# A change to a kernel

A Trainium2 kernel in Tile for eight cores. Each change is traced through the code before it is run; then its result is given, and at the end why.

## The inputs

From the reference program:

~~~python
D_MODEL = 1024
BATCH = 1
SEQ = 256
DEPTH = 2
DEC_BATCH = 1
DEC_SEQ = 512
PAST_LEN = 128
N_MIXERS = 2
N_A_LAYERS = (DEPTH + 1) // 2
N_B_LAYERS = DEPTH // 2
HEAD_DIM = 64
ROPE_THETA = 10000.0
RMS_EPS = 1e-6
BLOCK = 128
A_HEADS = D_MODEL // HEAD_DIM
A_KV_HEADS = A_HEADS // 4
A_GROUP = A_HEADS // A_KV_HEADS
A_Q_DIM = A_HEADS * HEAD_DIM
A_KV_DIM = A_KV_HEADS * HEAD_DIM
A_IN_DIM = A_Q_DIM + 2 * A_KV_DIM
WINDOW = 128
A_SPAN = BLOCK + 2 * WINDOW
B_HEADS = D_MODEL // (2 * HEAD_DIM)
B_QK_DIM = B_HEADS * 2 * HEAD_DIM
B_V_DIM = B_HEADS * 2 * HEAD_DIM
B_IN_DIM = 2 * B_QK_DIM + B_V_DIM
D_FF = int(math.ceil(8 * D_MODEL / 3 / 256) * 256)
kernel_name = "hybrid_swa_sink_diffattn_encoder"
_drawn_inputs = setup_float32
def setup_float32(seed: int = 0) -> dict:
    key = jax.random.key(0)
    ks = jax.random.split(key, 20)
    f32 = jnp.float32
    def w(k, shape, fan_in):
        return jax.random.normal(k, shape, f32) * (fan_in ** -0.5)
    def gain(k, shape):
        return 1.0 + 0.05 * jax.random.normal(k, shape, f32)
    return {
        "x_prompt": jax.random.normal(ks[0], (BATCH, SEQ, D_MODEL), f32),
        "x_sample": jax.random.normal(ks[1], (DEC_BATCH, DEC_SEQ, D_MODEL), f32),
        "norm_mix_pre": gain(ks[2], (DEPTH, D_MODEL)),
        "norm_mix_post": gain(ks[3], (DEPTH, D_MODEL)),
        "norm_ffn_pre": gain(ks[4], (DEPTH, D_MODEL)),
        "norm_ffn_post": gain(ks[5], (DEPTH, D_MODEL)),
        "a_w_in": w(ks[6], (N_A_LAYERS, D_MODEL, A_IN_DIM), D_MODEL),
        "a_w_o": w(ks[7], (N_A_LAYERS, A_Q_DIM, D_MODEL), A_Q_DIM),
        "a_sinks": jax.random.normal(ks[8], (N_A_LAYERS, A_HEADS), f32),
        "b_w_in": w(ks[9], (N_B_LAYERS, D_MODEL, B_IN_DIM), D_MODEL),
        "b_w_o": w(ks[10], (N_B_LAYERS, B_V_DIM, D_MODEL), B_V_DIM),
        "b_lambda_q1": 0.1 * jax.random.normal(ks[11], (N_B_LAYERS, HEAD_DIM), f32),
        "b_lambda_k1": 0.1 * jax.random.normal(ks[12], (N_B_LAYERS, HEAD_DIM), f32),
        "b_lambda_q2": 0.1 * jax.random.normal(ks[13], (N_B_LAYERS, HEAD_DIM), f32),
        "b_lambda_k2": 0.1 * jax.random.normal(ks[14], (N_B_LAYERS, HEAD_DIM), f32),
        "b_subln": gain(ks[15], (N_B_LAYERS, 2 * HEAD_DIM)),
        "ffn_w_gate_up": w(ks[16], (DEPTH, D_MODEL, 2 * D_FF), D_MODEL),
        "ffn_w_down": w(ks[17], (DEPTH, D_FF, D_MODEL), D_FF),
    }
def setup_float32(seed=0):
    import zlib
    import numpy as np
    out = dict(_drawn_inputs(seed))
    spreads = {}
    factors = {'a_sinks': 8.0, 'b_lambda_k2': 3.644}
    for name, (base, spread) in spreads.items():
        noise = np.random.default_rng([zlib.crc32(name.encode()), seed]).standard_normal(out[name].shape)
        drawn = base * np.exp(spread * noise) if base else spread * noise
        out[name] = __import__('jax').numpy.asarray(drawn.astype(out[name].dtype))
    for name, factor in factors.items():
        out[name] = (out[name] * factor).astype(out[name].dtype)
    return out
def setup_inputs():
    return {k: jnp.asarray(v).astype(jnp.bfloat16) for k, v in setup_float32(0).items()}
~~~

## The kernel

This version passes the check below.

~~~python
import math
import ml_dtypes
import numpy as np
import concourse.bass as bass
from concourse import mybir
BF = mybir.dt.bfloat16
F32 = mybir.dt.float32
ACT = mybir.ActivationFunctionType
ALU = mybir.AluOpType
AX = mybir.AxisListType
D = 1024
KT = D // 128
FF = 2816
FC = FF // 8
NEG = -1e30
EPS = 1e-6
LAM_INIT = 0.8 - 0.6 * math.exp(-0.3 * 1)
GROUPS = [list(range(8))]
def input_shard_spec():
    return {}
def _consts():
    p = np.arange(128)
    ident = np.eye(128, dtype=np.float32)
    perm = ident.reshape(128, 2, 2, 32)[:, :, ::-1, :].reshape(128, 128)
    ones = np.full((128, 128), 1.0 / D, np.float32)
    ones_h = np.full((128, 128), 1.0 / 128, np.float32)
    mask = np.zeros((128, 3, 128), np.float32)
    mask[:, 0, :] = np.where(p[None, :] >= p[:, None], 0.0, NEG)
    mask[:, 2, :] = np.where(p[None, :] <= p[:, None], 0.0, NEG)
    small = np.concatenate([ident, perm, ones, ones_h, mask.reshape(128, 384)], axis=1)
    inv = 1.0 / (10000.0 ** (np.arange(0, 64, 2, dtype=np.float32) / 64))
    ang = np.arange(512, dtype=np.float32)[None, :] * inv[p % 32][:, None]
    sgn = np.where((p % 64) < 32, -1.0, 1.0)[:, None]
    trig = np.concatenate([np.cos(ang), np.sin(ang) * sgn], axis=1)
    return small.astype(ml_dtypes.bfloat16), trig.astype(ml_dtypes.bfloat16)
class Stream:
    def __init__(self, name, x, n, out):
        self.name, self.x, self.n, self.out = name, x, n, out
        self.t = n // 8
        self.nt = n // 128
def kernel(tc, ins, outs):
    nc = tc.nc
    small_np, trig_np = _consts()
    small_d = nc.inline_tensor(small_np, name="small_consts")
    trig_d = nc.inline_tensor(trig_np, name="trig_consts")
    pid = nc.partition_id()
    from contextlib import ExitStack
    with ExitStack() as es:
        cp = es.enter_context(tc.sbuf_pool(name="cp", bufs=1))
        wp = es.enter_context(tc.sbuf_pool(name="wp", bufs=1))
        ap = es.enter_context(tc.sbuf_pool(name="ap", bufs=1))
        kp = es.enter_context(tc.sbuf_pool(name="kp", bufs=2))
        pm = es.enter_context(tc.psum_pool(name="pm", bufs=3))
        psc = es.enter_context(tc.psum_pool(name="psc", bufs=2))
        ptp = es.enter_context(tc.psum_pool(name="ptp", bufs=1))
        pob = es.enter_context(tc.psum_pool(name="pob", bufs=2))
        nc.scalar.preload_act_table_set("natural_log_exp_and_others")
        P = Stream("p", ins["x_prompt"], 256, outs[0])
        S = Stream("s", ins["x_sample"], 512, outs[1])
        def load_x(X):
            X.xt = []
            for i in range(X.nt):
                t = xall[:, X.x0 + i, :]
                nc.sync.dma_start(out=t, in_=X.x[0, i * 128 : (i + 1) * 128, :])
                X.xt.append(t)
        def load_own(X):
            X.xo = ap.tile([X.t, D], BF, name=f"xo_{X.name}")
            nc.sync.dma_start(out=X.xo[:], in_=X.x[0, bass.ds(pid * X.t, X.t), :])
        P.x0, S.x0 = 0, 2
        xall = wp.tile([128, 6, D], BF, name="xall", tag="wdn")
        load_x(P)
        cs = cp.tile([128, 896], BF, name="cs")
        nc.scalar.dma_start(out=cs[:], in_=small_d[:, :])
        ident, perm = cs[:, 0:128], cs[:, 128:256]
        ones, ones_h = cs[:, 256:384], cs[:, 384:512]
        mask = cs[:, 512:896]
        gl = cp.tile([65, 128], BF, name="gl")
        for a, nm in enumerate(["norm_mix_pre", "norm_mix_post", "norm_ffn_pre", "norm_ffn_post"]):
            nc.gpsimd.dma_start(
                out=gl[a * 16 : (a + 1) * 16, :], in_=ins[nm][:, :].rearrange("l (k p) -> (l k) p", p=128)
            )
        nc.gpsimd.dma_start(out=gl[64:65, :], in_=ins["b_subln"][0:1, :])
        trig = cp.tile([128, 1024], BF, name="trig")
        nc.scalar.dma_start(out=trig[:], in_=trig_d[:, :])
        cos, sin = trig[:, 0:512], trig[:, 512:1024]
        sk_b = cp.tile([128, 2], BF, name="sk_b")
        nc.gpsimd.dma_start(out=sk_b[:], in_=ins["a_sinks"][0, bass.ds(pid * 2, 2)].partition_broadcast(128))
        lam4 = cp.tile([128, 4, 64], BF, name="lam4")
        for a, nm in enumerate(["b_lambda_q1", "b_lambda_k1", "b_lambda_q2", "b_lambda_k2"]):
            nc.gpsimd.dma_start(out=lam4[:, a, :], in_=ins[nm][0, :].partition_broadcast(128))
        wA = wp.tile([128, KT, 320], BF, name="wA")
        awin = ins["a_w_in"][0].rearrange("(k p) c -> p k c", p=128)
        nc.sync.dma_start(out=wA[:, :, 0:128], in_=awin[:, :, bass.ds(pid * 128, 128)])
        kvh = pid // 2
        nc.sync.dma_start(out=wA[:, :, 128:192], in_=awin[:, :, bass.ds(kvh * 64 + 1024, 64)])
        nc.sync.dma_start(out=wA[:, :, 256:320], in_=awin[:, :, bass.ds(kvh * 64 + 1280, 64)])
        nc.gpsimd.tensor_copy(wA[:, :, 192:256], wA[:, :, 128:192])
        load_x(S)
        load_own(P)
        load_own(S)
        wo, wgu, wdn = [None, None], [None, None], [None, None]
        def load_wo(l, src):
            w = wp.tile([128, 8, D], BF, name=f"wo{l}", tag="wo", bufs=2)
            v = src.rearrange("(r p) c -> p r c", p=128)
            for i in range(8):
                nc.sync.dma_start(out=w[:, i, :], in_=v[:, i, :])
            wo[l] = w
        def load_gu(l):
            w = wp.tile([128, KT, 2, FC], BF, name=f"wgu{l}", tag="wgu")
            v = ins["ffn_w_gate_up"][l].rearrange("(k p) c -> p k c", p=128)
            for i in range(4):
                for a in range(2):
                    nc.sync.dma_start(
                        out=w[:, 2 * i : 2 * i + 2, a, :],
                        in_=v[:, 2 * i : 2 * i + 2, bass.ds(pid * FC + a * FF, FC)],
                    )
            wgu[l] = w
        def load_dn(l):
            w = wp.tile([128, 22, D], BF, name=f"wdn{l}", tag="wdn")
            src = ins["ffn_w_down"][l]
            for r in range(8):
                for m in range(2):
                    r0 = r * FC + m * 128
                    nc.sync.dma_start(out=w[:, 2 * r + m, :], in_=src[r0 : r0 + 128, :])
            tail = src.rearrange("(r q) c -> r q c", q=FC)[:, 256:352, :].rearrange("r (i j) c -> r i j c", j=6)
            for r in range(8):
                nc.sync.dma_start(out=w[16 * r : 16 * r + 16, 16:22, :], in_=tail[r])
            wdn[l] = w
        load_wo(0, ins["a_w_o"][0])
        load_gu(0)
        load_dn(0)
        wB = wp.tile([128, KT, 384], BF, name="wB")
        bwin = ins["b_w_in"][0].rearrange("(k p) c -> p k c", p=128)
        for a in range(3):
            nc.sync.dma_start(
                out=wB[:, :, a * 128 : (a + 1) * 128], in_=bwin[:, :, bass.ds(pid * 128 + a * 1024, 128)]
            )
        load_wo(1, ins["b_w_o"][0])
        load_gu(1)
        load_dn(1)
        gps = ptp.tile([128, 65], BF, name="gps", tag="tp")
        nc.tensor.transpose(gps[:, 0:64], gl[0:64, :], ident[0:64, 0:64])
        G = cp.tile([128, 64], F32, name="G")
        nc.vector.tensor_copy(G[:], gps[:, 0:64])
        gsub = cp.tile([128, 1], F32, name="gsub")
        glc = cp.tile([128, 1], BF, name="glc")
        nc.gpsimd.dma_start(out=glc[:], in_=ins["b_subln"][0, :].rearrange("(p o) -> p o", o=1))
        nc.vector.tensor_scalar(gsub[:], glc[:], 1.0 - LAM_INIT, None, ALU.mult)
        sink = cp.tile([128, 2], F32, name="sink")
        nc.vector.tensor_copy(sink[:], sk_b[:])
        epst = cp.tile([128, 1], F32, name="epst")
        nc.vector.memset(epst[:], EPS)
        lsum = cp.tile([128, 2], F32, name="lsum")
        ljunk = cp.tile([128, 64], F32, name="ljunk")
        for a in range(2):
            nc.vector.tensor_tensor_reduce(
                ljunk[:], lam4[:, 2 * a, :], lam4[:, 2 * a + 1, :], 1.0, 0.0, ALU.mult, ALU.add, lsum[:, a : a + 1]
            )
        lexp = cp.tile([128, 2], F32, name="lexp")
        nc.scalar.activation(lexp[:], lsum[:], ACT.Exp)
        neglam = cp.tile([128, 1], F32, name="neglam")
        nc.vector.tensor_tensor(neglam[:], lexp[:, 1:2], lexp[:, 0:1], ALU.subtract)
        nc.vector.tensor_scalar(neglam[:], neglam[:], LAM_INIT, None, ALU.subtract)
        def gcol(a, l, T):
            c = a * 16 + l * 8
            return G[:, c : c + 8].unsqueeze(2).broadcast_to([128, 8, T])
        def mean_rstd(X, sq, T, nm):
            ms = pm.tile([128, T], F32, name=f"ms{X.name}", tag="mm")
            for k in range(KT):
                nc.tensor.matmul(ms[:], lhsT=ones, rhs=sq[:, k, :], start=k == 0, stop=k == KT - 1)
            ln = kp.tile([128, T], F32, name=f"ln{X.name}")
            nc.scalar.activation(ln[:], ms[:], ACT.Ln, bias=epst[:])
            rs = kp.tile([128, T], F32, name=f"rs{X.name}")
            nc.scalar.activation(rs[:], ln[:], ACT.Exp, scale=-0.5)
            return rs
        def pre(X):
            X.hT = ap.tile([128, KT, X.n], BF, name=f"hT{X.name}", tag=f"hA{X.name}", bufs=2)
            ss = cp.tile([128, X.nt], F32, name=f"ss{X.name}")
            rs = cp.tile([128, X.nt], F32, name=f"rs0{X.name}")
            for i in range(X.nt):
                junk = kp.tile([128, D], BF, name="junk", bufs=1)
                nc.scalar.activation(junk[:], X.xt[i], ACT.Square, accum_out=ss[:, i : i + 1])
                nc.scalar.activation(rs[:, i : i + 1], ss[:, i : i + 1], ACT.Ln, bias=epst[:], scale=1.0 / D)
                nc.scalar.activation(rs[:, i : i + 1], rs[:, i : i + 1], ACT.Exp, scale=-0.5)
                xs = kp.tile([128, D], BF, name="xs")
                nc.vector.tensor_scalar(xs[:], X.xt[i], rs[:, i : i + 1], None, ALU.mult)
                tp = ptp.tile([128, KT, 128], BF, name="xtp", tag="tp")
                for k in range(KT):
                    nc.tensor.transpose(tp[:, k, :], xs[:, k * 128 : (k + 1) * 128], ident)
                h = X.hT[:, :, i * 128 : (i + 1) * 128]
                gb = G[:, 0:8].unsqueeze(2).broadcast_to([128, 8, 128])
                nc.vector.tensor_tensor(h, tp[:], gb, ALU.mult)
        def own(X):
            tp = ptp.tile([128, KT, X.t], BF, name="otp", tag="tp")
            for k in range(KT):
                nc.tensor.transpose(tp[:, k, :], X.xo[:, k * 128 : (k + 1) * 128], ident[0 : X.t, 0 : X.t])
            X.xT = ap.tile([128, KT, X.t], F32, name=f"xT0{X.name}", tag=f"xT{X.name}", bufs=2)
            nc.scalar.copy(X.xT[:], tp[:])
        def hcols(X, k):
            if X.hA is None:
                return X.hT[:, k, :]
            return X.hA[:, k, :] if X.flat else X.hA[:, :, k, :]
        def htile(X, k, i):
            h = X.hT if X.hA is None else X.hA
            return h[:, k, i * 128 : (i + 1) * 128]
        def rope(X, ps, scale, nm, l):
            n = X.n
            raw = kp.tile([128, n], BF, name=f"raw{X.name}", tag="raw")
            nc.scalar.activation(raw[:], ps[:], ACT.Copy, scale=scale)
            pr = pm.tile([128, n], F32, name="pr", tag="mm")
            nc.tensor.matmul(pr[:], lhsT=perm, rhs=raw[:], start=True, stop=True)
            t1 = kp.tile([128, n], BF, name=f"t1{X.name}", tag="t1")
            nc.vector.tensor_tensor(t1[:], raw[:], cos[:, 0:n], ALU.mult)
            t2 = kp.tile([128, n], BF, name=f"t2{X.name}", tag="t2")
            nc.vector.tensor_tensor(t2[:], pr[:], sin[:, 0:n], ALU.mult)
            r = ap.tile([128, n], BF, name=f"{nm}{l}{X.name}", tag=f"{nm}{X.name}")
            nc.vector.tensor_tensor(r[:], t1[:], t2[:], ALU.add)
            return r
        def qkv(X, l, w, vw):
            n = X.n
            res = []
            for a, scale in ((0, 0.125), (1, 1.0)):
                ps = pm.tile([128, n], F32, name="qk", tag="mm")
                for k in range(KT):
                    nc.tensor.matmul(
                        ps[:], lhsT=w[:, k, a * 128 : (a + 1) * 128], rhs=hcols(X, k), start=k == 0, stop=k == KT - 1
                    )
                res.append(rope(X, ps, scale, "qk"[a], l))
            X.q, X.k = res
            X.v = ap.tile([128, X.nt, 128], BF, name=f"v{l}{X.name}", tag=f"v{X.name}")
            vps = pm.tile([128, X.nt, vw], F32, name="vps", tag="mm")
            for i in range(X.nt):
                for k in range(KT):
                    nc.tensor.matmul(
                        vps[:, i, :], lhsT=htile(X, k, i), rhs=w[:, k, 256 : 256 + vw], start=k == 0, stop=k == KT - 1
                    )
            if vw == 128:
                nc.scalar.copy(X.v[:], vps[:])
            else:
                nc.scalar.copy(X.v[:, :, 0:64], vps[:])
                nc.vector.tensor_copy(X.v[:, :, 64:128], vps[:])
        def attn_a(X):
            n, nt = X.n, X.nt
            X.o = ap.tile([128, n], BF, name=f"oa{X.name}", tag=f"o{X.name}")
            for i in range(nt):
                lo, hi = max(0, i - 1), min(nt, i + 2)
                nb = hi - lo
                nk = nb * 128
                moff = (lo - i + 1) * 128
                m2 = kp.tile([128, 2], F32, name="m2", bufs=4)
                scs = []
                for h in range(2):
                    b = 64 * h
                    sc = psc.tile([128, 512], F32, name="sc", tag="sc")
                    nc.tensor.matmul(
                        sc[:, 0:nk],
                        lhsT=X.q[b : b + 64, i * 128 : (i + 1) * 128],
                        rhs=X.k[b : b + 64, lo * 128 : hi * 128],
                        start=True,
                        stop=True,
                    )
                    nc.vector.tensor_tensor_reduce(
                        sc[:, 0:nk], sc[:, 0:nk], mask[:, moff : moff + nk], 1.0, sink[:, h : h + 1],
                        ALU.add, ALU.max, m2[:, h : h + 1],
                    )
                    scs.append(sc)
                nm = kp.tile([128, 2], F32, name="nm", bufs=4)
                nc.vector.tensor_scalar(nm[:], m2[:], -1.0, None, ALU.mult)
                es = kp.tile([128, 2], F32, name="esk", bufs=4)
                nc.vector.tensor_tensor(es[:], sink[:], m2[:], ALU.subtract)
                nc.scalar.activation(es[:], es[:], ACT.Exp)
                den = kp.tile([128, 2], F32, name="den", bufs=4)
                p = kp.tile([128, 2, 384], BF, name="p")
                for h in range(2):
                    nc.scalar.activation(
                        p[:, h, 0:nk], scs[h][:, 0:nk], ACT.Exp, bias=nm[:, h : h + 1], accum_out=den[:, h : h + 1]
                    )
                rr = kp.tile([128, 2], F32, name="rr", bufs=4)
                nc.vector.tensor_tensor(rr[:], den[:], es[:], ALU.add)
                nc.vector.reciprocal(rr[:], rr[:])
                for h in range(2):
                    nc.vector.tensor_scalar(p[:, h, 0:nk], p[:, h, 0:nk], rr[:, h : h + 1], None, ALU.mult)
                tp = ptp.tile([128, 3, 2, 128], BF, name="tpa", tag="tp")
                for j in range(nb):
                    for h in range(2):
                        nc.tensor.transpose(tp[:, j, h, :], p[:, h, j * 128 : (j + 1) * 128], ident)
                pT = kp.tile([128, 3, 2, 128], BF, name="pT")
                nc.scalar.copy(pT[:, 0:nb], tp[:, 0:nb])
                ob = pob.tile([128, 256], F32, name="ob", tag="ob")
                for j in range(nb):
                    nc.tensor.matmul(
                        ob[:], lhsT=X.v[:, lo + j, :], rhs=pT[:, j, :, :], start=j == 0, stop=j == nb - 1
                    )
                for h in range(2):
                    b = 64 * h
                    nc.vector.tensor_copy(
                        X.o[b : b + 64, i * 128 : (i + 1) * 128], ob[b : b + 64, h * 128 : (h + 1) * 128]
                    )
        def attn_b(X):
            n, nt = X.n, X.nt
            ob = pob.tile([128, n], F32, name="obb", tag="ob")
            for i in range(nt):
                nm = kp.tile([128, 2], F32, name="nm", bufs=4)
                den = kp.tile([128, 2], F32, name="den", bufs=4)
                p = kp.tile([128, 2, 512], BF, name="pb")
                for h in range(2):
                    b = 64 * h
                    sc = psc.tile([128, 512], F32, name="sc", tag="sc")
                    nc.tensor.matmul(
                        sc[:, 0:n],
                        lhsT=X.q[b : b + 64, i * 128 : (i + 1) * 128],
                        rhs=X.k[b : b + 64, :],
                        start=True,
                        stop=True,
                    )
                    nc.vector.tensor_reduce(nm[:, h : h + 1], sc[:, 0:n], AX.X, ALU.max, negate=True)
                    nc.scalar.activation(
                        p[:, h, 0:n], sc[:, 0:n], ACT.Exp, bias=nm[:, h : h + 1], accum_out=den[:, h : h + 1]
                    )
                rr = kp.tile([128, 2], F32, name="rr", bufs=4)
                nc.vector.reciprocal(rr[:], den[:])
                nc.vector.tensor_tensor(rr[:, 1:2], rr[:, 1:2], neglam[:], ALU.mult)
                a = p[:, 0, :]
                nc.vector.tensor_scalar(p[:, 0, 0:n], p[:, 0, 0:n], rr[:, 0:1], None, ALU.mult)
                nc.vector.scalar_tensor_tensor(a[:, 0:n], p[:, 1, 0:n], rr[:, 1:2], p[:, 0, 0:n], ALU.mult, ALU.add)
                tp = ptp.tile([128, 4, 128], BF, name="tpb", tag="tp")
                for j in range(nt):
                    nc.tensor.transpose(tp[:, j, :], a[:, j * 128 : (j + 1) * 128], ident)
                aT = kp.tile([128, 4, 128], BF, name="aT")
                nc.scalar.copy(aT[:, 0:nt], tp[:, 0:nt])
                for j in range(nt):
                    nc.tensor.matmul(
                        ob[:, i * 128 : (i + 1) * 128], lhsT=X.v[:, j, :], rhs=aT[:, j, :], start=j == 0, stop=j == nt - 1
                    )
            sq = kp.tile([128, n], BF, name="sqh")
            nc.scalar.activation(sq[:], ob[:], ACT.Square)
            ms = pm.tile([128, n], F32, name="msh", tag="mm")
            nc.tensor.matmul(ms[:], lhsT=ones_h, rhs=sq[:], start=True, stop=True)
            ln = kp.tile([128, n], F32, name="lnh", bufs=1)
            nc.scalar.activation(ln[:], ms[:], ACT.Ln, bias=epst[:])
            nc.scalar.activation(ln[:], ln[:], ACT.Exp, scale=-0.5)
            X.o = ap.tile([128, n], BF, name=f"ob{X.name}", tag=f"o{X.name}")
            nc.vector.scalar_tensor_tensor(X.o[:], ob[:], gsub[:], ln[:], ALU.mult, ALU.mult)
        def a2a_o(X, l):
            X.orecv = ap.tile([128, 8, X.t], BF, name=f"or{l}{X.name}", tag=f"or{X.name}")
            with tc.collective(replica_groups=GROUPS, shared_outs=[X.orecv[:]], sems=1, stream=X.name) as cc:
                (recv,) = cc.sems
                inc = cc.remote_dma_broadcast_einops(
                    X.orecv[:], X.o[:], remote_sem=recv, rearrange="R p (S f) -> S p R f"
                )
                cc.wait_inc(recv, inc, acquire=[X.orecv[:]])
        def proj_o(X, l):
            m = pob.tile([128, KT, X.t], F32, name="mo", tag="ob")
            for d in range(KT):
                for r in range(8):
                    nc.tensor.matmul(
                        m[:, d, :], lhsT=wo[l][:, r, d * 128 : (d + 1) * 128], rhs=X.orecv[:, r, :],
                        start=r == 0, stop=r == 7,
                    )
            X.m = m
        def resid(X, l, which):
            T = X.t
            sq = kp.tile([128, KT, T], BF, name=f"sq{X.name}")
            nc.scalar.activation(sq[:], X.m[:], ACT.Square)
            mg = kp.tile([128, KT, T], F32, name=f"mg{X.name}")
            nc.vector.tensor_tensor(mg[:], X.m[:], gcol(which, l, T), ALU.mult)
            rs = mean_rstd(X, sq, T, "a")
            nc.vector.tensor_tensor(mg[:], mg[:], rs[:].unsqueeze(1).broadcast_to([128, KT, T]), ALU.mult)
            xn = ap.tile([128, KT, T], F32, name=f"xT{l}{which}{X.name}", tag=f"xT{X.name}", bufs=2)
            nc.vector.tensor_tensor(xn[:], X.xT[:], mg[:], ALU.add)
            X.xT = xn
        def prenorm_ag(X, l, which, tag):
            T = X.t
            sq = kp.tile([128, KT, T], BF, name=f"sq{X.name}")
            nc.scalar.activation(sq[:], X.xT[:], ACT.Square)
            xg = kp.tile([128, KT, T], F32, name=f"mg{X.name}")
            nc.vector.tensor_tensor(xg[:], X.xT[:], gcol(which, l, T), ALU.mult)
            rs = mean_rstd(X, sq, T, "b")
            h = ap.tile([128, KT, T], BF, name=f"h{tag}{X.name}", tag=f"h{X.name}")
            nc.vector.tensor_tensor(h[:], xg[:], rs[:].unsqueeze(1).broadcast_to([128, KT, T]), ALU.mult)
            X.flat = tag[0] == "m"
            shape = [128, KT, 8 * T] if X.flat else [128, 8, KT, T]
            X.hA = ap.tile(shape, BF, name=f"hA{tag}{X.name}", tag=f"hA{X.name}", bufs=2)
            with tc.collective(replica_groups=GROUPS, shared_outs=[X.hA[:]], sems=1, stream=X.name) as cc:
                (recv,) = cc.sems
                inc = cc.remote_dma_broadcast_einops(
                    X.hA[:], h[:], remote_sem=recv, repeat="R p k f -> S p k (R f)" if X.flat else "R p k f -> S p R k f"
                )
                cc.wait_inc(recv, inc, acquire=[X.hA[:]])
        def gate_up(X, l):
            n, T = X.n, X.t
            X.act = ap.tile([128, 8, 2, T], BF, name=f"act{X.name}")
            X.tail = ap.tile([96, 8, T], BF, name=f"tail{X.name}")
            for mt in range(3):
                rows = 128 if mt < 2 else 96
                gu = []
                for a in range(2):
                    ps = pm.tile([128, n], F32, name="gu", tag="mm")
                    for k in range(KT):
                        nc.tensor.matmul(
                            ps[0:rows, :], lhsT=wgu[l][:, k, a, mt * 128 : mt * 128 + rows], rhs=hcols(X, k),
                            start=k == 0, stop=k == KT - 1,
                        )
                    gu.append(ps)
                g, u = gu
                e = kp.tile([128, n], F32, name=f"e{X.name}", tag="ee")
                nc.scalar.activation(e[0:rows, :], g[0:rows, :], ACT.Exp, scale=-1.0)
                nc.vector.tensor_scalar(e[0:rows, :], e[0:rows, :], 1.0, None, ALU.add)
                nc.vector.reciprocal(e[0:rows, :], e[0:rows, :])
                s = kp.tile([128, n], BF, name=f"s{X.name}", tag="silu")
                nc.vector.tensor_tensor(s[0:rows, :], e[0:rows, :], g[0:rows, :], ALU.mult)
                dst = X.act[:, :, mt, :] if mt < 2 else X.tail[:]
                nc.vector.tensor_tensor(
                    dst,
                    s[0:rows, :].rearrange("p (r t) -> p r t", t=T),
                    u[0:rows, :].rearrange("p (r t) -> p r t", t=T),
                    ALU.mult,
                )
        def a2a_act(X, l):
            T = X.t
            X.arecv = ap.tile([128, 16, T], BF, name=f"ar{X.name}")
            X.trecv = ap.tile([128, 6, T], BF, name=f"tr{X.name}")
            with tc.collective(
                replica_groups=GROUPS, shared_outs=[X.arecv[:], X.trecv[:]], sems=1, stream=X.name
            ) as cc:
                (recv,) = cc.sems
                inc = cc.remote_dma_broadcast_einops(
                    X.arecv[:].rearrange("p (r m) t -> p r (m t)", m=2),
                    X.act[:].rearrange("p r m t -> p r (m t)"),
                    remote_sem=recv,
                    rearrange="R p S f -> S p R f",
                )
                inc += cc.remote_dma_broadcast_einops(
                    X.trecv[:], X.tail[:], remote_sem=recv, rearrange="R (i j) S f -> S (R i) j f", sizes={"j": 6}
                )
                cc.wait_inc(recv, inc, acquire=[X.arecv[:], X.trecv[:]])
        def down(X, l):
            m = pob.tile([128, KT, X.t], F32, name="md", tag="ob")
            for d in range(KT):
                for kt in range(22):
                    rhs = X.arecv[:, kt, :] if kt < 16 else X.trecv[:, kt - 16, :]
                    nc.tensor.matmul(
                        m[:, d, :], lhsT=wdn[l][:, kt, d * 128 : (d + 1) * 128], rhs=rhs, start=kt == 0, stop=kt == 21
                    )
            X.m = m
        def final(X):
            T = X.t
            y = kp.tile([128, KT, T], BF, name=f"yT{X.name}")
            nc.scalar.copy(y[:], X.xT[:])
            tp = ptp.tile([T, D], BF, name="ytp", tag="tp")
            for k in range(KT):
                nc.tensor.transpose(tp[:, k * 128 : (k + 1) * 128], y[:, k, :], ident)
            yo = ap.tile([T, D], BF, name=f"yo{X.name}")
            nc.vector.tensor_copy(yo[:], tp[:])
            ya = wp.tile([T, 8, D], BF, name=f"ya{X.name}", tag="wo", bufs=2)
            with tc.collective(replica_groups=GROUPS, shared_outs=[ya[:]], sems=1, stream=X.name) as cc:
                (recv,) = cc.sems
                inc = cc.remote_dma_broadcast_einops(ya[:], yo[:], remote_sem=recv, repeat="R p f -> S p R f")
                cc.wait_inc(recv, inc, acquire=[ya[:]])
            nc.sync.dma_start(out=X.out[0].rearrange("(r t) d -> t r d", t=T), in_=ya[:])
        P.hA = S.hA = None
        pre(P)
        qkv(P, 0, wA, 64)
        pre(S)
        attn_a(P)
        a2a_o(P, 0)
        own(P)
        own(S)
        qkv(S, 0, wA, 64)
        proj_o(P, 0)
        resid(P, 0, 1)
        prenorm_ag(P, 0, 2, "f0")
        attn_a(S)
        a2a_o(S, 0)
        gate_up(P, 0)
        a2a_act(P, 0)
        proj_o(S, 0)
        resid(S, 0, 1)
        prenorm_ag(S, 0, 2, "f0")
        down(P, 0)
        resid(P, 0, 3)
        prenorm_ag(P, 1, 0, "m1")
        gate_up(S, 0)
        a2a_act(S, 0)
        qkv(P, 1, wB, 128)
        attn_b(P)
        a2a_o(P, 1)
        down(S, 0)
        resid(S, 0, 3)
        prenorm_ag(S, 1, 0, "m1")
        proj_o(P, 1)
        resid(P, 1, 1)
        prenorm_ag(P, 1, 2, "f1")
        qkv(S, 1, wB, 128)
        attn_b(S)
        a2a_o(S, 1)
        gate_up(P, 1)
        a2a_act(P, 1)
        proj_o(S, 1)
        resid(S, 1, 1)
        prenorm_ag(S, 1, 2, "f1")
        down(P, 1)
        resid(P, 1, 3)
        final(P)
        gate_up(S, 1)
        a2a_act(S, 1)
        down(S, 1)
        resid(S, 1, 3)
        final(S)
~~~

## The check

Each version is built for the chip and then run in the instruction-level simulator with its race detector on. The run must end, and the outputs must be finite and agree with the reference within bounds. A version can fail by a data race, a semaphore race, a deadlock, NaN or inf, wrong values, a read of memory that it has not written, or a refusal by the build. The simulator fills memory that was never written with NaN and refuses most reads of bytes that still belong to an earlier tile. Tile gives a tile its slot at its first write; tiles of one tag take their slots in the order in which the code first writes them, while other ready work may be reordered; a deadlock over slots is found when the kernel is built. The race detector takes semaphore waits and drains, with what follows from them, as order. Queue order serves between TensorE's matmuls and transposes, except in the row-tile case below; on another engine it does not order a compute instruction's write after an earlier compute instruction's read, whatever the distance. It also counts as data races, when nothing orders them, two engines on one PSUM bank and 32-partition quadrant, reads included; two matmuls from different row tiles of one tiling mode into one bank and quadrant; and two Pool instructions in which different Q7 cores both read or both write the same 16 partitions, the cores being counted from each operand's start partition. A wait on an engine's compute instruction covers its earlier compute instructions. Most reads of SBUF or PSUM bytes last written under another tensor's name are refused, padding included.

## Change 1, to the kernel above

~~~diff
--- before.py
+++ after.py
@@ -302,7 +302,7 @@
             for i in range(nt):
                 nm = kp.tile([128, 2], F32, name="nm", bufs=4)
                 den = kp.tile([128, 2], F32, name="den", bufs=4)
-                p = kp.tile([128, 2, 512], BF, name="pb")
+                p = kp.tile([128, 2, 512], BF, name="pb", tag="p")
                 for h in range(2):
                     b = 64 * h
                     sc = psc.tile([128, 512], F32, name="sc", tag="sc")
@@ -326,7 +326,7 @@
                 tp = ptp.tile([128, 4, 128], BF, name="tpb", tag="tp")
                 for j in range(nt):
                     nc.tensor.transpose(tp[:, j, :], a[:, j * 128 : (j + 1) * 128], ident)
-                aT = kp.tile([128, 4, 128], BF, name="aT")
+                aT = kp.tile([128, 4, 128], BF, name="aT", tag="pT")
                 nc.scalar.copy(aT[:, 0:nt], tp[:, 0:nt])
                 for j in range(nt):
                     nc.tensor.matmul(
@@ -403,12 +403,14 @@
                         )
                     gu.append(ps)
                 g, u = gu
+                gc = kp.tile([128, n], BF, name=f"gc{X.name}", tag="gc")
+                nc.vector.tensor_scalar(gc[0:rows, :], g[0:rows, :], -40.0, None, ALU.max)
                 e = kp.tile([128, n], F32, name=f"e{X.name}", tag="ee")
-                nc.scalar.activation(e[0:rows, :], g[0:rows, :], ACT.Exp, scale=-1.0)
-                nc.vector.tensor_scalar(e[0:rows, :], e[0:rows, :], 1.0, None, ALU.add)
-                nc.vector.reciprocal(e[0:rows, :], e[0:rows, :])
+                nc.scalar.activation(e[0:rows, :], gc[0:rows, :], ACT.Exp, scale=-1.0)
+                nc.scalar.activation(e[0:rows, :], e[0:rows, :], ACT.Ln, bias=1.0)
                 s = kp.tile([128, n], BF, name=f"s{X.name}", tag="silu")
-                nc.vector.tensor_tensor(s[0:rows, :], e[0:rows, :], g[0:rows, :], ALU.mult)
+                nc.scalar.activation(s[0:rows, :], e[0:rows, :], ACT.Exp, scale=-1.0)
+                nc.vector.tensor_tensor(s[0:rows, :], s[0:rows, :], gc[0:rows, :], ALU.mult)
                 dst = X.act[:, :, mt, :] if mt < 2 else X.tail[:]
                 nc.vector.tensor_tensor(
                     dst,
~~~

### Trace

1. Hunks in order.
 - Hunk 1: `p` in `attn_b`, name "pb", moves to tag "p", which `attn_a` already uses for `[128, 2, 384]`. Pool `kp`, 2 slots.
 - Hunk 2: `aT` in `attn_b` moves to tag "pT", shared with `attn_a`'s `[128, 3, 2, 128]`.
 - Hunk 3, in `gate_up`: a new BF tile `gc` (tag "gc", 2 slots) takes `max(g, -40)` from PSUM. `e` becomes Exp(-gc), then Ln(e + 1). `s` becomes Exp(-e), then `s * gc`. The VectorE add and reciprocal on `e` go, and `g` has one reader left. No semaphore, collective or matmul index changes.

2. Space. Tag "p" holds max(1536, 2048) = 2048 bytes per slot, so it grows by 2 × 512 = 1024. The old tags "pb" and "aT" go: 2 × 2048 and 2 × 1024, together 6144. Tag "pT" stays at 1536 per slot. Tag "gc" adds 2 × 1024 = 2048. The net is 1024 + 2048 − 6144 = −3072 bytes per partition. SBUF use falls and PSUM use is unchanged.

3. Can sharing tag "p" form a slot cycle? First writes follow code order: `attn_a(P)` gives 2 tiles, `attn_a(S)` 4, `attn_b(P)` 2, `attn_b(S)` 4, alternating over slots 0 and 1. The first "pb" tile is the seventh, so it takes the slot of the fifth, from `attn_a(S)` at i = 2. That tile's last readers are its transposes into `tpa`. They need `ptp`'s slot, `ident` and `rr`, none of which comes from `attn_b`. No `attn_a` call stands after an `attn_b` call, so the new wait points only backward in the code. Within one trip a single "p" tile is live. The same holds for "pT": its last readers are the `ob` matmuls, which depend on `X.v` and the `ob` slot. The `ob` slots in `pob` turn over in unchanged code order, and their earlier holders (`mo`, `md`, `ob`) are evacuated by work ahead of `attn_b`. No cycle closes.

4. Does a reader in `attn_b` meet bytes of an old `attn_a` tile?
 - For P, n = 256: the two Exp activations write `p[:, 0, 0:256]` and `p[:, 1, 0:256]`. The scaling, `scalar_tensor_tensor` on `a[:, 0:n]`, and transposes j = 0, 1 read columns 0 to 255 only. Columns 256 to 511 stay unread.
 - For S, n = 512: all columns are written and all are read at j = 0..3.
 - `aT[:, 0:nt]` is written by `nc.scalar.copy(aT[:, 0:nt], tp[:, 0:nt])` and read at j < nt: 2 blocks for P, 4 for S.
 Every byte read has first been written under the new tile's name.

5. Are old readers ordered before the new writers? The transposes that read the old `p` run on TensorE and the new first write is ScalarE's Exp. These are engine-tracked tile accesses, and Tile makes the slot's release depend on all accessors. The new first write therefore waits for those transposes. For "pT" the old readers are matmuls and the new writer is a ScalarE copy; the same release covers them.

6. `gc`: who writes and who reads? `nc.vector.tensor_scalar(gc[0:rows, :], g[0:rows, :], -40.0, None, ALU.max)` reads one PSUM tensor and writes BF to SBUF; VectorE may read PSUM, and the narrow-write rule concerns PSUM outputs only. Rows are 128, 128, 96 for mt = 0, 1, 2. The ScalarE Exp reads `gc[0:rows]`, as does the last multiply, so the unwritten rows 96 to 127 at mt = 2 are never touched. All operands start at partition 0, so no two SBUF inputs differ in quadrant.

7. PSUM "mm" slots. Per mt, `g` and `u` take two of three slots. `g` is freed after the clamp, `u` after the last multiply. At mt = 1 the new `g` takes the third slot and the new `u` the one freed by the old `g`, whose reader needs only `g` and a `gc` slot. A `gc` slot is freed by the multiply two tiles back, which depends on ScalarE work over `e` and `s`. No loop. VectorE reading `g` while TensorE writes `u` touches separate banks: for S each tile is 512 × 4 = 2048 bytes, one bank, and PSUM tiles are padded to one bank.

8. ScalarE chain. `e` is F32: Exp writes it, Ln reads and rewrites it in place, and a second Exp writes `s`. Does the in-place Ln read `e` before Exp has landed? Tile tracks the read-after-write on `e` and emits the waits. VectorE's in-place `s * gc` follows the ScalarE write of `s` under the same tracking; both inputs are BF at equal offsets. Each in-place output matches its input exactly, so no partial overlap arises.

9. Is `bias=1.0` legal? The Trainium skill's ScalarE page says scale and bias may be immediates or per-partition pointers. The kernel keeps EPS in a tile `epst`, which raises the question of how the builder takes a float bias; those lines are not printed. Nothing visible refuses the value 1.0. Some uncertainty remains here.

10. Function tables. Exp and Ln share the preloaded set "natural_log_exp_and_others", as that page's list of sets shows. A set switch would in any case cost time and not change values.

11. Values. Algebra: exp(−ln(1 + exp(−g))) = 1/(1 + exp(−g)), so `s` is again silu.
 - g = −40: exp(40) ≈ 2.4e17, Ln ≈ 40, Exp(−40) ≈ 4e−18, product ≈ −1.7e−16. All finite in F32 and BF.
 - g = 0: 1, ln 2, 0.5, product 0.
 - g = 8: 3.4e−4, 3.4e−4, 0.9997, product about 8.
 Ln's argument lies in [1, 2.4e17], never 0 or inf. Below −40 silu is near 0, so the clamp hides nothing.

12. Precision. `gc` rounds g to BF, relative 2⁻⁹, and sigmoid is rounded once more before the product. The gate weights use fan-in 1024 on normalised input, so |g| is of order 1, reaching perhaps 5. At g = −5 the input error is about 0.01, a one-percent shift of a value near −0.03. Typical elements gain errors near 0.3 percent, comparable to the BF rounding already applied to `s` and `act`, and averaged over 2816 terms in `down`.

13. Forecast. No fault that is certain on every schedule turned up. The riskiest new access is "pb" landing on a slot that `attn_a`'s transposes have just read; Tile's release for tag "p" and the written range `p[:, h, 0:n]` close it. What is left over is the builder's handling of `bias=1.0` and the extra BF rounding, both judged small. The version should pass.

Verdict before the run: it passes the check (chance of passing: 89 in 100).

### Result

The version passed the check.

## Why change 1 passed

A near version was refused by the build:

~~~text
ValueError: Not enough space for pool "kp" with 50.125 kb per partition, max_allocated=0 in MemoryType.SB. There was 48.84375 kb per partition left
Pool allocated at kernel.py:65
~~~

From that version to this one:

~~~diff
--- before.py
+++ after.py
@@ -303,5 +303,5 @@
                 nm = kp.tile([128, 2], F32, name="nm", bufs=4)
                 den = kp.tile([128, 2], F32, name="den", bufs=4)
-                p = kp.tile([128, 2, 512], BF, name="pb")
+                p = kp.tile([128, 2, 512], BF, name="pb", tag="p")
                 for h in range(2):
                     b = 64 * h
@@ -327,5 +327,5 @@
                 for j in range(nt):
                     nc.tensor.transpose(tp[:, j, :], a[:, j * 128 : (j + 1) * 128], ident)
-                aT = kp.tile([128, 4, 128], BF, name="aT")
+                aT = kp.tile([128, 4, 128], BF, name="aT", tag="pT")
                 nc.scalar.copy(aT[:, 0:nt], tp[:, 0:nt])
                 for j in range(nt):
~~~

The tightest place is space in pool `kp`. The near version has the same `gate_up` lines but gives `p` and `aT` in `attn_b` their own tags. The build refused it: `kp` needed 50.125 kb with 48.84375 kb left.

With `tag="p"` and `tag="pT"` the separate "pb" slots (2 × 2048 bytes) and "aT" slots (2 × 1024) go. Tag "p" grows from 1536 to 2048 bytes per slot, and "pT" stays at 1536. That saves 5120 bytes, so `kp` needs 45.125 kb and 3.71875 kb stay free. The kernel before the change lacks the 2048-byte "gc" and so needed 48.125 kb. It fitted with 0.71875 kb to spare, which "gc" alone would have overrun. The rule is in the language description: tiles of one tag share `bufs` slots sized to the largest.

Sharing is safe because every `attn_a` call precedes every `attn_b` call, so each reused slot waits only on earlier code. Tile also waits for all accessors of the old tile. `attn_b` reads only the columns `0:n` and blocks `0:nt` that it wrote.

`gate_up` stays sound: exp(−ln(1 + exp(−g))) is the sigmoid, and the clamp at −40 keeps Exp finite.

On a chip. No chip run of this version is shown, and a pass in the simulator leaves that open.

The trace in hindsight. Step 2 decided it: its net of −3072 bytes recounts correctly (1024 + 2048 − 6144) and agrees with the message, since 48.125 kb less 3 kb is 45.125 kb. It formed no pool total, so it did not show that "gc" alone would have overrun the pool by 1.28125 kb. Steps 3 to 5 rightly closed slot order, stale bytes and old readers. Two details are false, and neither changes the verdict. Step 6 says that the last multiply reads `gc`; the reader is the multiply before it, into `s`, while the last one reads `s` and `u`. Step 12 gives the BF rounding as relative 2⁻⁹; with 8 significant bits it can reach 2⁻⁸, so near g = −5 the input error can be 0.0156 and not only about 0.01. Step 9 left open how the builder takes `bias=1.0`; the pass settles that it is accepted. Step 12 rested on estimated sizes of `g`; the pass settles that the extra BF rounding stays within the bounds of this check.

To carry over. When a change adds a tile to a nearly full pool, add up what the tag merges in the same change free, taking slots times the largest tile of each tag, and check that the merged tags' first writes reuse slots only from earlier code.
